# A change to a kernel

A Trainium2 kernel in Tile. Each change is traced through the code before it is run; then its result is given, and at the end why.

## The inputs

From the reference program:

~~~python
D_MODEL = 1024
BATCH = 1
SEQ = 512
DEPTH = 2
N_MIXERS = 2
HEAD_DIM = 128
N_MAIN_HEADS = 12
N_MEM_HEADS = 4
N_MEM = 256
INNER = (N_MAIN_HEADS + N_MEM_HEADS) * HEAD_DIM
MAIN_W = N_MAIN_HEADS * HEAD_DIM
MEM_W = N_MEM_HEADS * HEAD_DIM
RET_KEY_DIM = HEAD_DIM // 2
BLOCK_Q = 128
RET_CHUNK = 128
ROPE_BASE = 10000.0
EPS = 1e-6
NEG = -1e30
FOX_IN = 3 * MAIN_W + N_MAIN_HEADS + MEM_W + INNER
RET_IN = 2 * N_MAIN_HEADS * RET_KEY_DIM + MAIN_W + MEM_W + INNER
N_FOX = len(range(0, DEPTH, N_MIXERS))
N_RET = len(range(1, DEPTH, N_MIXERS))
DEPTH_2 = 1
CHUNK = 64
CONV_A_GROUPS = 8
CONV_A_GROUP_DIM = D_MODEL // 16
CONV_A_DIM = CONV_A_GROUPS * CONV_A_GROUP_DIM
CONV_A_WIDTH = 3
DN_HEADS = 4
DN_HEAD_DIM = D_MODEL // 8
DN_DIM = DN_HEADS * DN_HEAD_DIM
DN_CONV_WIDTH = 4
MIX_DIM = CONV_A_DIM + DN_DIM
IN_PROJ_DIM = 3 * CONV_A_DIM + 4 * DN_DIM + 2 * DN_HEADS
N_GROUPS = 4
EXPERTS_PER_GROUP = 8
N_EXPERTS = N_GROUPS * EXPERTS_PER_GROUP
TOP_K = 2
def setup_inputs(seed=0):
    out = dict(first_inputs(seed))
    for name, value in second_inputs(seed + 1).items():
        if name != "x":
            out[name + "_2"] = value
    return out
def setup_inputs(seed=0):
    import zlib
    import numpy as np
    out = dict(_drawn_inputs(seed))
    spreads = {}
    factors = {'mem_norm_g': 6.966}
    for name, (base, spread) in spreads.items():
        noise = np.random.default_rng([zlib.crc32(name.encode()), seed]).standard_normal(out[name].shape)
        drawn = base * np.exp(spread * noise) if base else spread * noise
        out[name] = __import__('jax').numpy.asarray(drawn.astype(out[name].dtype))
    for name, factor in factors.items():
        out[name] = (out[name] * factor).astype(out[name].dtype)
    return out
~~~

## The kernel

This version passes the check below. Parts that the changes do not touch are left out, as marked.

~~~python
import math
from contextlib import ExitStack
import numpy as np
import concourse.bass as bass
import concourse.tile as tile
from concourse import mybir
from concourse.bass import ds
F32 = mybir.dt.float32
F32R = mybir.dt.float32r
I32 = mybir.dt.int32
U32 = mybir.dt.uint32
BF16 = mybir.dt.bfloat16
# ... lines 13 to 17 left out
P = 128
S = 512
NT = S // P
# ... lines 21 to 30 left out
CAP = 64
NPAIR = NE // 2
SLOTS = NE * CAP
# ... lines 34 to 54 left out
def constants():
# ... lines 56 to 61 left out
    half = 32
    inv = (1.0 / (np.float32(10000.0) ** (np.arange(half, dtype=np.float32) / np.float32(half)))).astype(np.float32)
    ang = (np.arange(S, dtype=np.float32)[:, None] * inv[None, :]).astype(np.float32).astype(np.float64)
    cos = np.cos(ang).astype(np.float32).reshape(NT, P, half).transpose(1, 0, 2)
    sin = np.sin(ang).astype(np.float32).reshape(NT, P, half).transpose(1, 0, 2)
# ... lines 67 to 82 left out
    c["eend"] = np.broadcast_to(np.tile(CAP * (np.arange(NE) + 1.0), NT)[None, :], (P, NT * NE))
# ... lines 84 to 105 left out
class Model:
# ... lines 107 to 113 left out
    def pool(self, name, bufs=1, space=None, stack=None, side=None):
# ... lines 115 to 420 left out
        self.mwa = self.pool("mwa", NWA, side="right")
# ... lines 422 to 451 left out
    def silu2(self, pool, src, n=512, thtag="th", bufs=2, thb=1):
        nc = self.nc
        th = pool.tile([P, n], F32, tag=thtag, bufs=thb, name="th")
        nc.scalar.activation(th, src, AF.Tanh, scale=0.5)
        s = pool.tile([P, n], F32, tag="sz", bufs=bufs, name="sz")
        nc.vector.scalar_tensor_tensor(out=s, in0=th, scalar=1.0, in1=src, op0=ALU.add, op1=ALU.mult)
# ... lines 458 to 490 left out
        wk = self.pool("foxw", 2, stack=st)
# ... lines 492 to 588 left out
    def pair(pool, h, l, bufs=1):
# ... lines 590 to 661 left out
    def out_router(self, W, heads):
# ... lines 663 to 677 left out
        self.io3 = rp.tile([P, 2, CAP], F32, tag="io3", name="io3")
# ... lines 679 to 686 left out
        V.tensor_scalar(out=self.e64b, in0=self.eend[0:1, :], scalar1=float(-CAP), scalar2=None, op0=ALU.add)
# ... lines 688 to 765 left out
        wk = self.pool("retw", 1, stack=st)
# ... lines 767 to 874 left out
        on = wk.tile([P, NT, 2, P], F32, tag="on", name="on")
# ... lines 876 to 909 left out
        wk = self.pool("dnw", 1, stack=st, side="right")
# ... lines 911 to 915 left out
        db = cp.tile([P, 4], F32, tag="dtb", name="dtb")
# ... lines 917 to 1049 left out
    def dn_head(self, wk, h, Wr, C, sc):
# ... lines 1051 to 1054 left out
        def T4(tag, bufs=1):
# ... lines 1056 to 1067 left out
        for n, (nm, c0) in enumerate((("k", 2048), ("q", 1536), ("v", 2560))):
# ... lines 1069 to 1072 left out
            th = wk.tile([P, S], F32, tag="dtmp", bufs=2, name="th")
            SC.activation(th, y, AF.Tanh, scale=0.5)
            s = wk.tile([P, S], F32, tag="cs", bufs=2, name="cs")
            V.scalar_tensor_tensor(out=s, in0=th, scalar=1.0, in1=y, op0=ALU.add, op1=ALU.mult)
# ... lines 1077 to 1167 left out
                self.mm(pt[:, t * 64:(t + 1) * 64], X[:, t, :], cols(Y, 1)[:, t], True, True)
            px = self.att()
            for i in (0, 32, 64):
                for t in range(NT):
                    self.mm(px[i:i + 2 * b, t * b:(t + 1) * b], Y[i:i + 2 * b, t, i:i + 2 * b],
                            X[i:i + 2 * b, t, i:i + b], True, True)
                V.tensor_tensor(X[i:i + 2 * b, :, i:i + b], X[i:i + 2 * b, :, i:i + b],
                                px[i:i + 2 * b, :NT * b].rearrange("p (t r) -> p t r", r=b), op=ALU.subtract)
            V.tensor_tensor(flat(XT, 1), flat(XT, 1), comp(pt), op=ALU.subtract)
        on, sq = T4("Y", 2), T4("dtmp", 2)
        s4 = self.sm.tile([P, NT], F32, tag="s4", name="s4")
        St = None
        for t in range(NT):
            r = vb[:, t, :]
            if t:
                pk = self.trp()
                self.mm(pk[:, :P], KT[:, t, :], St, True, True)
                V.scalar_tensor_tensor(out=r, in0=pk[:, :P], scalar=sc["nbG"][:, t, h:h + 1], in1=r,
                                       op0=ALU.mult, op1=ALU.add)
            pv = self.trp()
            self.mm(pv[:, :P], XT[:, t, :], r, True, True)
            vn = wk.tile([P, P], F32, tag="vn", bufs=2, name="vn")
            SC.activation(vn, pv[:, :P], AF.Copy)
            po = self.att()
            self.mm(po[:, :P], ET[:, t, :], vn, True, True)
            if t:
                self.mm(po[:, P:2 * P], QT[:, t, :], St, True, True)
            if t < NT - 1:
                pS = self.trp()
                self.mm(pS[:, :P], kdec[:, t, :], vn, True, True)
                Sn = wk.tile([P, P], F32, tag="St", bufs=2, name="St")
                if t == 0:
                    V.tensor_copy(Sn, pS[:, :P])
                else:
                    V.scalar_tensor_tensor(out=Sn, in0=St, scalar=egl[:, t:t + 1], in1=pS[:, :P],
                                           op0=ALU.mult, op1=ALU.add)
                St = Sn
            SC.activation(on[:, t, :], po[:, :P], AF.Copy)
            if t:
                V.scalar_tensor_tensor(out=on[:, t, :], in0=po[:, P:2 * P], scalar=sc["eG"][:, t, h:h + 1],
                                       in1=on[:, t, :], op0=ALU.mult, op1=ALU.add)
            SC.activation(sq[:, t, :], on[:, t, :], AF.Square, accum_out=s4[:, t:t + 1])
            if t >= NT - 2:
                lo = 0 if t < NT - 1 else t
                r = self.rsqrt(self.sm, s4[:, lo:t + 1], "do%d" % (t - lo), 1.0 / P, EPS)
                for u in range(lo, t + 1):
                    SC.activation(on[:, u, :], on[:, u, :], AF.Copy, scale=r[:, u - lo:u - lo + 1])
        po = self.att()
        for t in range(NT):
            self.tr(po[:, t * P:(t + 1) * P], on[:, t, :])
        yield po
    def moe(self, psd):
        nc, A = self.nc, self.A
        V, SC, G = nc.vector, nc.scalar, nc.gpsimd
        st = self.ctx
        mc = self.pool("mc", 1, stack=st)
        self.mwb = self.pool("mwb", NWB, stack=st)
        wk = self.pool("mwk", 1, stack=st)
        self.wk = wk
        self.junkp, self.junkt = wk, "mhT"
        io3 = self.io3
        et = mc.tile([P, NPAIR, 1], F32, tag="et", name="et")
        blks = []
        for p in range(NPAIR):
            w = {}
            for j in range(2):
                for n, src in (("g", "w_gate_2"), ("u", "w_up_2"), ("d", "w_down_2")):
                    w[n, j] = A[src][0, 2 * p + j]
            nc.gpsimd.tensor_scalar(out=et[:, p, :], in0=self.hm64[:, 1:2], scalar1=float(2 * p), scalar2=None, op0=ALU.add)
            blks.append(dict(base=float(p * P), io=io3, w=w, n=2, e=et[:, p, :], cut=p == NPAIR - 1))
        nb = NPAIR
        self.blk0 = blks[0]
        self.route(mc)
        for b in blks:
            b["dest"] = self.dest
        psd.close()
        self.pg = self.pool("pg", 2, PSUM)
        self.pd = self.pool("pd", 1, PSUM)
        self.patt = self.ptr = self.pool("pm", 4, PSUM)
        step = self.first_T(blks[0])
# ... lines 1248 to 1260 stand in the diff
                self.act_T(blks[p], 0)
                self.y_out(blks[p - 1])
# ... lines 1263 to 1277 stand in the diff
            for k in range(2):
                c = slice(n * 512, (n + 1) * 512)
                nc.sync.dma_start(wx[k][:, :, c], wd[:, 2 * k:2 * k + 2, c])
        gb = self.wtile()[:, 0:D]
        nc.sync.dma_start(gb, A["final_norm_g_2"][None, :].to_broadcast([P, D]))
        ot = [self.wtile().rearrange("p (t d) -> p t d", t=2) for _ in range(2)]
        self.final2(TAIL, gb, ot, blks[-1], wx)
        self.overflow(mc, wk, io3, gb, ot, *ov)
    def route(self, mc):
        nc = self.nc
        V, SC = nc.vector, nc.scalar
        wk = self.wk
        cnt = [0, 0]
        def T(n, tag=None):
            cnt[0] += 1
            if n == NE:
                cnt[1] += 1
                i = cnt[1] + 1
                return sc[i // 4 + 1][:, i % 4 * P:(i % 4 + 1) * P].rearrange("p (t n) -> p t n", t=NT)
            return wk.tile([P, NT, n], F32, tag=tag or f"r{cnt[0]}", name=f"r{cnt[0]}")
        def b(a, n):
            return a.to_broadcast([P, NT, n])
        def fl(a):
            return a.rearrange("p t n -> p (t n)")
        def top(v, n):
            m, i = (sc[2][:, k * 32:k * 32 + 32].rearrange("p (t n) -> p t n", t=NT) for k in (2 * n, 2 * n + 1))
            i = i.bitcast(U32)
            for t in range(NT):
                V.max(out=m[:, t, :], in_=v[:, t, :])
                V.max_index(out=i[:, t, :], in_max=m[:, t, :], in_values=v[:, t, :])
            return m, i
        onesb, eend = self.onesb, self.eend
        iota = self.io3[:, 0, :]
        sc = [wk.tile([P, 512], F32, tag=n, name="sc") for n in ("yh0", "yl0", "yh1", "yl1")]
        gm, gi = top(self.lgg, 0)
        ne = T(4)
        V.tensor_tensor(ne, iota[:, None, :4].to_broadcast([P, NT, 4]), b(gi[:, :, 0:1], 4), op=ALU.not_equal)
        lm = T(NE)
        V.scalar_tensor_tensor(out=fl(lm).rearrange("p (g e) -> p g e", e=8),
                               in0=fl(ne)[:, :, None].to_broadcast([P, NT * 4, 8]), scalar=-1e30,
                               in1=fl(self.lge).rearrange("p (g e) -> p g e", e=8), op0=ALU.mult, op1=ALU.add)
        oh = sc[0][:, 0:2 * P].rearrange("p (i t n) -> p i t n", i=2, t=NT)
        sl, ge = sc[0][:, 2 * P:3 * P], sc[0][:, 3 * P:]
        q = sc[1][:, 0:2 * P].rearrange("p (i n) -> p i n", i=2)
        mx, mi = top(lm, 1)
        for i in range(2):
            V.tensor_tensor(oh[:, i], iota[:, None, :NE].to_broadcast([P, NT, NE]), b(mi[:, :, i:i + 1], NE),
                            op=ALU.is_equal)
        gm, m1, m2 = gm[:, :, 0:1], mx[:, :, 0:1], mx[:, :, 1:2]
        ohb = mc.tile([P, NT, NE], BF16, tag="ohb", name="ohb")
        V.tensor_tensor(ohb, oh[:, 0], oh[:, 1], op=ALU.add)
        ohf = fl(ohb)
        pp = self.att()
        self.mm(pp[:, :P], onesb[0:1, :], self.e64b, True, False)
        for s in range(NT):
            self.mm(pp[:, s * NE:P], onesb if s else self.ustb, ohf[:, :P - s * NE], False, s == NT - 1)
        pw = self.trp()
        for i in range(NWARM):
            self.mm(pw[:, :P], self.ident, self.x[:, NT - 1, D - P:], True, True)
        V.tensor_tensor(ge, pp[:, :P], eend, op=ALU.is_ge)
        V.scalar_tensor_tensor(out=sl, in0=ge, scalar=float(1 << 20), in1=pp[:, :P], op0=ALU.mult, op1=ALU.add)
        ohv = oh.rearrange("p i t n -> p i (t n)")
        V.tensor_tensor(q, ohv, sl[:, None, :].to_broadcast([P, 2, P]), op=ALU.mult)
        dest = mc.tile([P, 2 * NT], F32, tag="dest", name="dest")
        V.tensor_reduce(dest, q.rearrange("p i (t n) -> p (i t) n", n=NE), axis=AX.X, op=ALU.add)
        self.blk0["dest"] = self.dest = dest
        self.rt = (oh, ohf, sl, ge, q, sc[3], onesb)
        self.build_S(self.blk0)
        first = self.last
        self.rest(first)
        G = nc.gpsimd
        gx = T(4)
        r = gx[:, :, 3:4]
        rr = self.rsqrt(self.sm, self.ss4, "rm", 1.0 / D, EPS, G)
        G.tensor_copy(r[:, :, 0], rr)
        dg, dx = T(4), T(NE)
        d2, ng, nm, gs = T(1), T(1), T(1), T(2)
        gp, sm = gs[:, :, 0:1], gs[:, :, 1:2]
        for n, m in ((ng, gm), (nm, m1)):
            G.tensor_tensor(n, m, r, op=ALU.mult)
# ... lines 1358 to 1374 left out
        self.gxs = mc.tile([P, NT, 8], F32R, tag="gxs", name="gxs")
        G.tensor_copy(self.gxs[:, :, 0:4], gx)
        G.tensor_tensor(self.gxs[:, :, 4:8], gx, self.gxs[:, :, 0:4].bitcast(F32), op=ALU.subtract)
    def spill(self, mc):
        nc = self.nc
        V = nc.vector
        oh, ohf, sl, ge, q, sc, onesb = self.rt
        pt = self.att()
        for t in range(NT):
            self.mm(pt[:, :NE], onesb, ohf[:, t * NE:(t + 1) * NE], t == 0, t == NT - 1)
        cnt = sc[:, 0 * NE:1 * NE]
        V.tensor_copy(cnt, pt[:, :NE])
        nb = sc[:, 1 * NE:2 * NE]
        V.tensor_scalar(out=nb, in0=cnt, scalar1=float(CAP), scalar2=None, op0=ALU.is_gt)
        for m in range(2, 8):
            V.scalar_tensor_tensor(out=nb, in0=cnt, scalar=float(CAP * m), in1=nb, op0=ALU.is_gt, op1=ALU.add)
        end = sc[:, 2 * NE:3 * NE]
        ones = sc[:, 3 * NE:4 * NE]
        V.memset(ones, 1.0)
        V.tensor_tensor_scan(end, ones, nb, initial=0.0, op0=ALU.mult, op1=ALU.add)
        base = sc[:, 4 * NE:5 * NE]
        V.tensor_tensor(base, end, nb, op=ALU.subtract)
        ebt = mc.tile([P, MAXOV], F32, tag="ebt", name="ebt")
        for i in range(MAXOV):
            cmp = sc[:, (8 + i % 2) * NE:(9 + i % 2) * NE]
            V.tensor_scalar(out=cmp, in0=end, scalar1=float(i), scalar2=None, op0=ALU.is_le)
            V.tensor_reduce(ebt[:, i:i + 1], cmp, axis=AX.X, op=ALU.add)
        V.tensor_scalar(out=ebt, in0=ebt, scalar1=float(NE - 1), scalar2=None, op0=ALU.min)
        tab = mc.tile([1, MAXOV + 1], I32, tag="tab", name="tab")
        V.tensor_copy(tab[:, :MAXOV], ebt[0:1, :])
        V.tensor_copy(tab[:, MAXOV:MAXOV + 1], end[0:1, NE - 1:NE])
        V.tensor_scalar(out=base, in0=base, scalar1=float(CAP), scalar2=float(SLOTS), op0=ALU.mult, op1=ALU.add)
        eend = self.eend[:, :NE]
        V.tensor_tensor(base, base, eend, op=ALU.subtract)
        V.tensor_scalar(out=base, in0=base, scalar1=float(-(1 << 20)), scalar2=None, op0=ALU.add)
        gv = ge.rearrange("p (t n) -> p t n", n=NE)
        V.tensor_tensor(gv, gv, base[:, None, :].to_broadcast([P, NT, NE]), op=ALU.mult)
        V.tensor_tensor(sl, sl, ge, op=ALU.add)
        V.tensor_tensor(q, oh.rearrange("p i t n -> p i (t n)"), sl[:, None, :].to_broadcast([P, 2, P]), op=ALU.mult)
        dest = mc.tile([P, 2 * NT], F32, tag="dest2", name="dest2")
        V.tensor_reduce(dest, q.rearrange("p i (t n) -> p (i t) n", n=NE), axis=AX.X, op=ALU.add)
        return dest, ebt, tab
    def build_S(self, blk):
        nc, wk = self.nc, self.wk
        V = nc.vector
        S3 = wk.tile([P, NT, P], F32R, tag="S3", name="S3")
        iof = blk["io"].rearrange("p a n -> p (a n)")
        dest = blk["dest"]
        if not isinstance(blk["base"], float) or blk["base"]:
            db = wk.tile([P, 2 * NT], F32, tag="db", bufs=2, name="db")
            V.tensor_scalar(out=db, in0=dest, scalar1=blk["base"], scalar2=None, op0=ALU.subtract)
            dest = db
        for t in range(NT):
            V.tensor_scalar(out=S3[:, t, :], in0=iof, scalar1=dest[:, t:t + 1], scalar2=None, op0=ALU.is_equal)
            self.last = V.scalar_tensor_tensor(out=S3[:, t, :], in0=iof, scalar=dest[:, NT + t:NT + t + 1],
                                               in1=S3[:, t, :].bitcast(F32), op0=ALU.is_equal, op1=ALU.add)
        blk["S3"] = S3
    def first_T(self, blk):
        nc, wk = self.nc, self.wk
# ... lines 1434 to 1436 left out
        def step(q):
            ps = self.att()
            for k in range(2 * q, 2 * q + 2):
                o = ps[:, k % 2 * P:(k % 2 + 1) * P]
                for t in range(NT):
                    self.mm(o, xk[t][:, k, :], blk["S3"][:, t, :].bitcast(F32), t == 0, t == NT - 1)
# ... lines 1443 to 1450 left out
    def gather(self, blk):
        nc, wk = self.nc, self.wk
        hH, hL = self.xs
        S3 = blk["S3"]
# ... lines 1455 to 1457 left out
        for q in range(2):
            ps = self.att()
            for t in range(NT):
                self.mm(ps, S3[:, t, :], hH[:, t, :].rearrange("p (n k) -> p n k", k=KD)[:, :, 4 * q:4 * q + 4], t == 0, False)
                self.mm(ps, S3[:, t, :], hL[:, t, :].rearrange("p (n k) -> p n k", k=KD)[:, :, 4 * q:4 * q + 4], False, t == NT - 1)
# ... lines 1463 to 1465 left out
    def gather_T(self, blk):
        nc, wk = self.nc, self.wk
        V, SC = nc.vector, nc.scalar
        hT = wk.tile([P, KD, P], F32, tag="mhT", name="mhT")
        for q in range(2):
            gk = blk["g"][q].rearrange("p (n k) -> p k n", k=4)
            ps = self.trp()
            for k in range(4):
                self.tr(ps[:, k * P:(k + 1) * P], gk[:, k, :])
            pv = ps.rearrange("p (k n) -> p k n", k=4)
            if q:
                for k in range(4):
                    SC.activation(hT[:, 4 + k, :], pv[:, k, :], AF.Copy, scale=self.gv[:, 4 + k:5 + k])
            else:
                V.tensor_tensor(hT[:, 0:4, :], pv, self.gv[:, 0:4, None].to_broadcast([P, 4, P]), op=ALU.mult)
        blk["hT"] = hT
    def slot_T(self, blk):
        wk, SC = self.wk, self.nc.scalar
        ps = self.trp()
        for t in range(NT):
            self.tr(ps[:, t * P:(t + 1) * P], blk["S3"][:, t, :].bitcast(F32))
        blk["ST"] = [wk.tile([P, S], F32R, tag=f"ST{s}", name=f"ST{s}") for s in range(2)]
        SC.activation(blk["ST"][0], ps, AF.Copy)
        for i in range(2):
            SC.activation(blk["ST"][1][(1 - i) * CAP:(2 - i) * CAP, :], ps[i * CAP:(i + 1) * CAP, :], AF.Copy)
    def gates(self, blk, late=False):
        nc, wk = self.nc, self.wk
        V = nc.vector
        ps = self.trp()
        for t in range(NT):
            self.mm(ps[:, :8], blk["S3"][:, t, :], self.gxs[:, t, :], t == 0, t == NT - 1)
        a = wk.tile([P, 8], F32, tag="ga", bufs=2, name="ga")
        V.tensor_copy(a, ps[:, :8])
        V.tensor_tensor(a[:, 0:4], a[:, 0:4], a[:, 4:8], op=ALU.add)
        blk["r"] = a[:, 3:4]
        V.tensor_tensor(a[:, 4:5], a[:, 1:2], blk["e"], op=ALU.is_equal)
        V.tensor_scalar(out=a[:, 5:6], in0=a[:, 4:5], scalar1=-1.0, scalar2=1.0, op0=ALU.mult, op1=ALU.add)
        gt = wk.tile([P, 4], F32, tag="gt", bufs=2, name="gt")
        V.tensor_tensor(a[:, 5:6], a[:, 5:6], a[:, 2:3], op=ALU.mult)
        V.scalar_tensor_tensor(out=gt[:, 0:1], in0=a[:, 0:1], scalar=a[:, 4:5], in1=a[:, 5:6], op0=ALU.mult, op1=ALU.add)
        us = gt[:, 2:4]
        if late:
            for j in range(2):
                for i in range(2):
                    V.tensor_copy(us[i * CAP:(i + 1) * CAP, j:j + 1], a[j * CAP:(j + 1) * CAP, 3:4])
            V.tensor_tensor(gt[:, 0:1], gt[:, 0:1], a[:, 3:4], op=ALU.mult)
        else:
            V.memset(us[0:CAP, :], 1.0)
        for j in range(2):
            V.tensor_copy(us[CAP:P, j:j + 1], gt[j * CAP:(j + 1) * CAP, 0:1])
        blk["us"] = us
    def gate_up(self, blk, j, step=None, half=None):
        nc, wk = self.nc, self.wk
        w, hT = blk["w"], blk["hT"]
        pg = self.pg.tile([P, 512], F32, tag="pg", name="pg")
        for hf in range(2):
            wt = []
            for n in ("g", "u"):
                x = self.wtile()
                xv = x.rearrange("p (k f) -> p k f", k=4)
                nc.sync.dma_start(xv, w[n, j].rearrange("(p k) f -> p k f", k=KD)[:, hf * 4:hf * 4 + 4, :])
                wt.append(xv)
            for k in range(4):
                kk = hf * 4 + k
                if step and kk % 2 == 0 and kk < 6:
                    step(kk // 2 + 1)
                for i in range(2):
                    self.mm(pg[i * CAP:(i + 1) * CAP, :], hT[:, kk, j * CAP:(j + 1) * CAP], wt[i][:, k, :],
                            kk == 0, kk == KD - 1)
            if half and not hf:
                half()
        blk["pg", j] = pg
        if not step:
            self.gu_out(blk, j)
    def gu_out(self, blk, j):
        nc, wk, pg = self.nc, self.wk, blk["pg", j]
        gu = wk.tile([P, FF], F32, tag="ST1" if "first" in blk and not j else "yl1", name="gu")
        nc.scalar.activation(gu, pg, AF.Copy, scale=blk["us"][:, j:j + 1])
        blk["gu", j] = gu
    def wtile(self):
# ... lines 1546 to 1552 stand in the diff
        ps = self.trp()
# ... lines 1554 to 1560 stand in the diff
        blk["h2", j] = th
    def down(self, blk, j, half=None):
        nc = self.nc
        if j == 0:
            blk["pd"] = [self.pd.tile([P, 512], F32, tag=f"pd{i}", name=f"pd{i}") for i in range(2)]
        for hf in range(2):
            xv = self.wtile().rearrange("p (k n) -> p k n", k=2)
            nc.sync.dma_start(xv, blk["w"]["d", j].rearrange("(p k) n -> p k n", k=4)[:, hf * 2:hf * 2 + 2, :])
            for k in range(2):
                self.down_k(blk, j, hf * 2 + k, xv[:, k, :], (0, 1))
            if half and not hf:
                half()
    def down_k(self, blk, j, k, x, halves):
        h2, pd = blk["h2", j], blk["pd"]
        if blk["cut"]:
            for nh in halves:
                for q in range(2):
                    i = q ^ j
                    self.mm(pd[nh][i * CAP:(i + 1) * CAP, q * 256:(q + 1) * 256], h2[:, k, :],
                            x[:, nh * 512 + q * 256:nh * 512 + (q + 1) * 256], k == 0, k == 3)
            return
        for i in range(2):
            nh = i ^ j
            self.mm(pd[nh][i * CAP:(i + 1) * CAP, :], h2[:, k, :], x[:, nh * 512:(nh + 1) * 512], k == 0, k == 3)
    def y_out(self, blk, halves=(0, 1), engs=None):
        nc, wk = self.nc, self.wk
        V, SC = engs or (nc.vector, nc.scalar)
        blk.setdefault("y", [])
        for nh in halves:
            yh = wk.tile([P, 512], F32R, tag=f"yh{nh}", name=f"yh{nh}")
            yl = wk.tile([P, 512], F32R, tag=f"yl{nh}", name=f"yl{nh}")
            lo, hi = (0, P) if blk["n"] == 2 else (nh * CAP, nh * CAP + CAP)
            pd, ST = blk["pd"][nh][lo:hi, :], [x[lo:hi, :] for x in blk["ST"]]
            h, l = yh[lo:hi, :], yl[lo:hi, :]
            SC.activation(h, pd, AF.Copy)
            V.tensor_tensor(l, pd, h.bitcast(F32), op=ALU.subtract)
            cs = [(slice(0, 256), 0), (slice(256, 512), 1)] if blk["cut"] else [(slice(0, 512), nh)]
            blk["y"].append([(h[:, c], l[:, c], ST[q], c) for c, q in cs])
    def combine(self, blk, parts):
        for t, nh in parts:
            ps = self.att()
            self.combine_mm(blk, t, nh, ps)
            xv = self.x[:, t, nh * 512:(nh + 1) * 512]
            self.nc.vector.tensor_tensor(xv, ps, xv, op=ALU.add)
    def combine_mm(self, blk, t, nh, ps):
        for h, l, ST, c in blk["y"][nh]:
            self.mm(ps[:, c], ST[:, t * P:(t + 1) * P], h, True, False)
            self.mm(ps[:, c], ST[:, t * P:(t + 1) * P], l, False, True)
    def overflow(self, mc, wk, io3, gb, ot, dest, ebt, tab):
        nc, A, tc = self.nc, self.A, self.tc
        V = nc.vector
        V.memset(io3[:, 1, :], -1e9)
        ob = mc.tile([P, 2], F32, tag="ob", name="ob")
        V.memset(ob[:, 0:1], float(SLOTS))
        V.memset(ob[:, 1:2], 0.0)
        n = nc.values_load(tab[0:1, MAXOV:MAXOV + 1], min_val=0, max_val=MAXOV,
                           skip_runtime_bounds_check_because="at most 15 blocks of 64 overflow 1024 assignments")
        self.pe = nc.tensor
        with tc.For_i(0, n, 1) as iv:
            e = nc.values_load(tab[0:1, bass.ds(iv, 1)], engines=[mybir.EngineType.SP], min_val=0, max_val=NE - 1,
                               skip_runtime_bounds_check_because="clamped to the last expert on chip")
            w = {(k, 0): A[src][0, bass.ds(e, 1)].rearrange("o a b -> (o a) b")
                 for k, src in (("g", "w_gate_2"), ("u", "w_up_2"), ("d", "w_down_2"))}
            sel = wk.tile([P, MAXOV], F32, tag="sel", name="sel")
            V.tensor_scalar(out=sel, in0=io3[:, 0, :MAXOV], scalar1=ob[:, 1:2], scalar2=None,
                            op0=ALU.is_equal)
            V.tensor_tensor(sel, sel, ebt, op=ALU.mult)
            ecol = wk.tile([P, 1], F32, tag="ecol", name="ecol")
            V.tensor_reduce(ecol, sel, axis=AX.X, op=ALU.add)
            blk = dict(base=ob[:, 0:1], io=io3, w=w, n=1, e=ecol, dest=dest, cut=False)
            self.build_S(blk)
            self.gather(blk)
            self.gather_T(blk)
            self.slot_T(blk)
            self.gate_up(blk, 0)
            self.act_T(blk, 0)
            self.down(blk, 0)
            self.y_out(blk)
            self.combine(blk, [(t, n) for n in range(2) for t in range(NT)])
            V.tensor_scalar(out=ob[:, 0:1], in0=ob[:, 0:1], scalar1=float(CAP), scalar2=None, op0=ALU.add)
            V.tensor_scalar(out=ob[:, 1:2], in0=ob[:, 1:2], scalar1=1.0, scalar2=None, op0=ALU.add)
            self.final2(TAIL2, gb, ot)
    def final2(self, seq, gb, ot, blk=None, wx=None):
# ... lines 1644 to 1646 left out
        ov = self.out.rearrange("(t p) d -> p t d", p=P)
# ... lines 1648 to 1654 left out
        for op in seq.split():
# ... lines 1656 to 1688 left out
            elif op == "d":
                nc.sync.dma_start(ov[:, i, c], o)
# ... lines 1691 to 1711 left out
~~~

## The check

Each version is built for the chip and then run in the instruction-level simulator with its race detector on. The run must end, and the outputs must be finite and agree with the reference within bounds. A version can fail by a data race, a semaphore race, a deadlock, NaN or inf, wrong values, a read of memory that it has not written, or a refusal by the build. The simulator fills memory that was never written with NaN and refuses most reads of bytes that still belong to an earlier tile. Tile gives a tile its slot at its first write; tiles of one tag take their slots in the order in which the code first writes them, while other ready work may be reordered; a deadlock over slots is found when the kernel is built.

## Change 1, to the kernel above

~~~diff
--- before.py
+++ after.py
@@ -1248,13 +1248,19 @@
         step(0)
         blks[0]["first"] = True
         self.pe = self.ordered(nc.tensor)
+        ov = []
         for p in range(nb):
             more = p + 1 < nb
             def sums():
-                self.combine(blks[p - 1], [(t, n) for n in range(2) for t in range(NT)])
+                if p:
+                    self.combine(blks[p - 1], [(t, n) for n in range(2) for t in range(NT)])
+                else:
+                    self.act_T(blks[0], 0)
                 self.slot_T(blks[p])
                 if more:
                     self.build_S(blks[p + 1])
+                if not p:
+                    ov.extend(self.spill(mc))
             self.gate_up(blks[p], 0, None if p else step)
             if p:
                 self.down(blks[p - 1], 1)
@@ -1263,15 +1269,15 @@
             else:
                 self.gates(blks[0], True)
                 self.gu_out(blks[0], 0)
-                self.act_T(blks[0], 0)
-                self.slot_T(blks[0])
-                self.build_S(blks[1])
-                ov = self.spill(mc)
-            self.gate_up(blks[p], 1, half=sums if p else None)
+            if not more:
+                sums()
+            self.gate_up(blks[p], 1, half=sums if more else None)
             if more:
                 self.gather(blks[p + 1])
-            self.down(blks[p], 0, (lambda: self.gather_T(blks[p + 1])) if more else None)
-            self.act_T(blks[p], 1)
+                self.down(blks[p], 0, lambda: self.gather_T(blks[p + 1]))
+                self.act_T(blks[p], 1)
+            else:
+                self.down(blks[p], 0, lambda: self.act_T(blks[p], 1, "S3"))
         wd = blks[-1]["w"]["d", 1].rearrange("(p k) n -> p k n", k=4)
         wx = [self.wtile().rearrange("p (k n) -> p k n", k=2) for _ in range(2)]
         for n in range(2):
@@ -1546,7 +1552,7 @@
         i = self.nw % (NWA + NWB)
         self.nw += 1
         return (self.mwa if i < NWA else self.mwb).tile([P, 2048], F32, tag="mw", name="mw")
-    def act_T(self, blk, j):
+    def act_T(self, blk, j, tag="h2"):
         nc, wk = self.nc, self.wk
         V, SC = nc.vector, nc.scalar
         guk = blk["gu", j].rearrange("p (n k) -> p k n", k=4)
@@ -1554,7 +1560,7 @@
         for k in range(4):
             self.tr(ps[:, k * P:(k + 1) * P], guk[:, k, :])
         pv = ps.rearrange("p (k i n) -> p k i n", k=4, i=2)
-        th = wk.tile([P, 4, CAP], F32, tag="h2", name="h2")
+        th = wk.tile([P, 4, CAP], F32, tag=tag, name="h2")
         SC.activation(th, pv[:, :, 0, :], AF.Tanh, scale=0.5)
         V.scalar_tensor_tensor(out=th, in0=th, scalar=1.0, in1=pv[:, :, 0, :], op0=ALU.add, op1=ALU.mult)
         V.scalar_tensor_tensor(out=th, in0=th, scalar=0.5, in1=pv[:, :, 1, :], op0=ALU.mult, op1=ALU.mult)
~~~

### Trace

1. The hunks in order.
   - Loop head: `ov = []`. `sums` gains a `p == 0` branch with `act_T(blks[0], 0)`, and calls `spill` when `not p`. This touches, among others, tags `h2`, `ST0`, `ST1`, `S3`, `db`, `yh0`, `yl0`, `yl1` and the four `pm` PSUM slots.
   - Loop body: for p = 0 the work that stood between `gu_out` and `gate_up(…, 1)` moves to the middle of `gate_up(blks[0], 1)`. For the last p, `sums()` moves to before `gate_up`.
   - Last block: `act_T(blks[p], 1, "S3")` runs as the `half` of `down(…, 0)`.
   - `act_T` gains a `tag` parameter, default `"h2"`.

2. Python names. NE = 32 from N_EXPERTS, so NPAIR = 16 and p runs 0 to 15. `sums` and the lambdas read `p` and `more`, but each is called inside its own trip, so they see current values. `spill` returns `dest, ebt, tab`. `ov.extend` stores those three and `*ov` passes them to `overflow`. At p = 0 `more` is true, so `sums` goes in as `half`; `if half and not hf` calls it once. `ov` is filled exactly once.

3. Trip 0, tag `ST1`. `gu_out(blks[0], 0)` writes `gu` under `"ST1"`, as `"first" in blk and not j`. Could `slot_T` claim that slot before `act_T` has read `gu`? In `sums`, `act_T(blks[0], 0)` comes first and its four transposes are the last readers of `gu`. `slot_T` then writes the new `ST1`. The release waits only for earlier work, so no cycle forms.

4. Trip 0, tag `yl1`. `spill` works in `sc[3]`, which is the `yl1` tile, while `gate_up(blks[0], 1)` ends in `gu_out(blks[0], 1)`, whose `gu` takes tag `yl1` (j = 1). Does the new nesting put that `gu` before `spill`? `half()` is called after hf = 0, and `gu_out` follows the whole hf loop. The code order is spill, then `gu`. The last readers in `spill` include the `tensor_scalar` steps over `end` and `base`; none depends on hf = 1 matmuls. Of the other scratch tags, `yh0` and `yl0` are next written by `gather(blks[1])` in trip 0 and `yh1` by `y_out(blks[0])` in trip 1. This closes.

5. Trip 0, `S3` and `h2`. `gates(blks[0], True)` reads S3 of block 0 before `gate_up(…, 1)`; `slot_T(blks[0])` reads it inside `sums`; then `build_S(blks[1])` writes the one slot. The `first_T` steps 1 to 3 ran in `gate_up(blks[0], 0, step)`. `gather(blks[1])` follows. `h2` of (0, 0) is written in `sums` and read by `down(blks[0], 0)` afterwards; `act_T(blks[0], 1)` comes after that `down`. All readers precede the next owner.

6. PSUM in trip 0. The pools take pg 2 + pd0 and pd1 + pm 4 = 8 banks. The open group in `pg` of (0, 1) is interrupted after kk = 3 by transposes and count matmuls. Could their start flags clear its written bits? The Trainium skill (PSUM page) limits the clear to the 2 KiB bank and quadrants written. The inserted work goes to `self.trp()` and `self.att()`, both from `pm`, so to other banks. The group resumes at kk = 4 with start false and accumulates. The two halves i = 0 and 1 lie on partitions 0–63 and 64–127, in disjoint quadrants.

7. Ordered PE queue in trip 0. The transposes in `act_T` wait for `gu`, which needs `pg` of (0, 0) and `us` from `gates`; both sit earlier on PE. `spill` on PE reads only `onesb` and `ohf`, both written before the loop. The second `pg` slot is free. Weight DMAs of hf = 1 take `wtile` slots of `mwa` that were not used before. Nothing waits on a later PE instruction.

8. A middle trip, p = 7. `sums` takes the `if p` branch: combine of block 6, `slot_T(7)`, `build_S(8)`, as before. `down` and `act_T` keep their order and tags. No change.

9. Last trip, `sums()` early. Before it come `down(blks[14], 1)`, `act_T(blks[15], 0)` and `y_out(blks[14])`. Combine of block 14 reads `blk["y"]` and ST of block 14; both exist. `slot_T(15)` then replaces `ST0` and `ST1` after these reads. `gu` (15, 0) held `yl1` and was read by `act_T` before `y_out` took `yl1`. Combine then reads that `yl1`, and `gu_out(blks[15], 1)` takes it after. Moving combine earlier only makes this sequence looser. `build_S` is skipped since `more` is false.

10. Last trip, `h2` in slot `S3`. `down(blks[15], 0)` still has k = 2, 3 to do with `h2` (15, 0) when `half` runs. One buffer of tag `h2` would put the write of (15, 1) ahead of those reads and stall the ordered PE only if PE waited on it. Does the new tag avoid the question? The tile goes to tag `S3`, whose block 15 owner has readers `gather(15)` in trip 14 and `slot_T(15)` in `sums()`. `gates` for p > 0 is not printed in the loop; its caller lies in omitted lines. `gu_out(15, 0)` needs `us`, so the gates matmuls precede it. All S3 reads are over by then.

11. Size and type of that tile. [P, 4, 64] F32 is 1024 bytes per partition. The S3 tile, [P, 4, 128] F32R, is 2048. The slot is sized to the larger, so the pool does not grow. `act_T` writes all 4 × 64 elements with Tanh and then rewrites them in place before any matmul.

12. The interruption in `down(blks[15], 0)`. Its groups are in pd0 and pd1, cut by q, with i = q for j = 0. Transposes go to `pm`, so a group open after k = 1 keeps its bits. `gu` (15, 1) exists after `gate_up(blks[15], 1)`. Later `down_k` with j = 1 starts in quadrants whose j = 0 groups ended at k = 3; clearing bits there leaves data intact.

13. Life of the `S3` tile after the loop. `final2(TAIL, …, blks[-1], wx)` reads `blk["h2", 1]` through `down_k`. Whether `final2` also takes scratch under tag `S3` is in omitted lines, so it stays open. `overflow` calls `build_S` only after `final2`, and that write waits for the tail matmuls. Inside the loop block j = 0 uses the default `h2`; each trip writes `S3` anew.

14. Weighing. The riskiest new access is the write of `h2` (15, 1) into the `S3` slot. It is closed by `slot_T(blks[p])` in the early `sums()`, the last printed reader of block 15's S3. The `yl1` exchange in trip 0 closes because `gu_out` stands after the hf loop. Only an unseen use of `S3` in the tail could turn this into a slot cycle. The forecast is that the version passes.

Verdict before the run: it passes the check (chance of passing: 88 in 100).

### Result

The version passed the check.

## Why change 1 passed

A near version deadlocked:

~~~text
DeadlockException: Deadlock detected!
Tile S3_12859 (needed by I-12862, InstTensorScalarPtr from kernel.py::1433) is waiting for a slot of tag 'S3' (without tag= or offset=, a tile's tag is its name) of pool 'mwk' (bufs=1); all of that tag's slots are held by S3_12585.
Tile db_13286 (needed by I-13287, InstTensorScalarPtr from kernel.py::1430) is waiting for a slot of tag 'db' (without tag= or offset=, a tile's tag is its name) of pool 'mwk' (bufs=2); all of that tag's slots are held by db_12860, db_13073.
Tile sc_12321 (needed by I-12623, InstMemset from kernel.py::1398) is waiting for a slot of tag 'yl1' of pool 'mwk' (bufs=1); all of that tag's slots are held by gu_12608.
[cut]
~~~

From that version to this one:

~~~diff
--- before.py
+++ after.py
@@ -1249,4 +1249,5 @@
         blks[0]["first"] = True
         self.pe = self.ordered(nc.tensor)
+        ov = []
         for p in range(nb):
             more = p + 1 < nb
@@ -1259,4 +1260,6 @@
                 if more:
                     self.build_S(blks[p + 1])
+                if not p:
+                    ov.extend(self.spill(mc))
             self.gate_up(blks[p], 0, None if p else step)
             if p:
@@ -1270,6 +1273,4 @@
                 sums()
             self.gate_up(blks[p], 1, half=sums if more else None)
-            if not p:
-                ov = self.spill(mc)
             if more:
                 self.gather(blks[p + 1])
~~~

The tightest place is tag `yl1` of pool `mwk` (bufs=1) in trip 0. `route` names a `yl1` tile as `sc[3]`, and `spill` works in it: `cnt`, `nb`, `end`, `ones`, `base`, `cmp`. `gu_out(blks[0], 1)`, at the end of `gate_up(blks[0], 1)`, writes `gu` under the same tag.

Here `ov.extend(self.spill(mc))` stands in `sums`, which `if half and not hf` calls after hf = 0. All of `spill` is therefore coded before that `gu`, and the slot passes from `sc` to `gu` once `spill` is done.

The near version called `ov = self.spill(mc)` after `self.gate_up(blks[p], 1, half=sums if more else None)`. Its message shows the reversed order: `sc_12321`, needed by I-12623 (InstMemset, so `V.memset(ones, 1.0)`), waits for `yl1`, held by `gu_12608`. The waits for `S3_12859` and `db_13286` belong to later `build_S` calls and are likely downstream. The message is cut, and the link that keeps `gu_12608` from being released is not named.

The deciding rule is that a tile takes its slot at its first write, and one tag is served in code order. It comes from the checker's stated rules, and the message bears it out. The kernel before the change also had `spill` ahead of `gate_up(…, 1)`.

The trace in hindsight. The forecast was right. Step 4 decided it: it asked whether `gu` could come before `spill` on `yl1`, and closed on `half()` being called after hf = 0 with `gu_out` after the loop. Step 14 ranked the `S3` reuse above it, but the near run failed on `yl1`.



Step 10 rested on left-out lines for where `gates` is called when p > 0. Step 13 left open whether `final2` uses tag `S3`. The pass settles that no slot cycle arises there and that the values agree in the simulator. Behaviour on a chip was not run.

To carry over. When a call that writes scratch tiles moves past another function in a pool with bufs=1, list the tags each one first writes, nested helpers such as `gu_out` included, and check that the earlier-named tile's work is still coded before the next tile of that tag.
